# A change to a kernel

A Trainium2 kernel in Tile. Each change is traced through the code before it is run; then its result is given, and at the end why.

## The inputs

From the reference program:

~~~python
D_MODEL = 1024
BATCH = 1
SEQ = 128
DEPTH = 1
DEC_BATCH = 1
DEC_SEQ = 1024
PAST_LEN = 128
GRID_W = 64
N_DIR = 2
RWKV_HEADS = 8
RWKV_HEAD_DIM = 64
RWKV_WIDTH = RWKV_HEADS * RWKV_HEAD_DIM
DECAY_LORA = 64
ICLR_LORA = 64
GATE_LORA = 128
MLSTM_HEADS = 4
MLSTM_HEAD_DIM = 128
MLSTM_WIDTH = MLSTM_HEADS * MLSTM_HEAD_DIM
MLSTM_CHUNK = 64
D_FF = 2816
RMS_EPS = 1e-6
RWKV_GN_EPS = 64e-5
MLSTM_GN_EPS = 1e-5
DECAY_SCALE = 0.606531
RWKV_COLS = 3 * RWKV_WIDTH + N_DIR * DECAY_LORA + N_DIR * ICLR_LORA + GATE_LORA
MLSTM_COLS = 4 * MLSTM_WIDTH + 2 * N_DIR * MLSTM_HEADS
GATE_COLS = 2 * D_MODEL
IN_COLS = RWKV_COLS + MLSTM_COLS + GATE_COLS
kernel_name = 'bidir_rwkv7_mlstm_prefix_dit_step'
_first_inputs = setup_inputs
_narrow_inputs = setup_inputs
~~~

The reference program's inputs, by name, type and shape:

~~~text
x_prompt: float32 [1, 128, 1024]
x_sample: float32 [1, 1024, 1024]
c: float32 [1, 1024]
state_rwkv: float32 [1, 1, 2, 8, 64, 64]
state_mlstm_C: float32 [1, 1, 2, 4, 128, 128]
state_mlstm_n: float32 [1, 1, 2, 4, 128]
state_mlstm_m: float32 [1, 1, 2, 4]
c_ctx: float32 [1024]
ada_w: float32 [1, 1024, 6144]
ada_b: float32 [1, 6144]
norm_g: float32 [1, 4, 1024]
w_in: float32 [1, 1024, 6032]
rwkv_mu: float32 [1, 1920]
rwkv_w0: float32 [1, 2, 512]
rwkv_w_up: float32 [1, 2, 64, 512]
rwkv_a0: float32 [1, 2, 512]
rwkv_a_up: float32 [1, 2, 64, 512]
rwkv_g_up: float32 [1, 128, 512]
rwkv_kk_scale: float32 [1, 512]
rwkv_k_a: float32 [1, 512]
rwkv_r_k: float32 [1, 8, 64]
rwkv_lnx_g: float32 [1, 512]
rwkv_lnx_b: float32 [1, 512]
mlstm_conv: float32 [1, 3, 3, 1024]
mlstm_gate_b: float32 [1, 2, 2, 4]
mlstm_gn_g: float32 [1, 512]
w_branch_rwkv: float32 [1, 512, 1024]
w_branch_mlstm: float32 [1, 512, 1024]
w_out: float32 [1, 1024, 1024]
ffn_up: float32 [1, 1024, 5632]
ffn_conv: float32 [1, 3, 3, 2816]
ffn_conv_b: float32 [1, 2816]
ffn_down: float32 [1, 2816, 1024]
~~~

## The kernel

This version passes the check below. Parts that the changes do not touch are left out, as marked.

~~~python
from contextlib import ExitStack
import numpy as np
import concourse.bass as bass
import concourse.tile as tile
from concourse import mybir
F32 = mybir.dt.float32
F32R = mybir.dt.float32r
AF = mybir.ActivationFunctionType
ALU = mybir.AluOpType
PSUM = bass.MemoryType.PSUM
DRAM = bass.MemoryType.DRAM
T = 1152
NB = 9
G3 = 384
D = 1024
LC = 64
# ... lines 17 to 21 left out
PARAM_ROWS = [
    ("ada_b", 48), ("norm_g", 32), ("rwkv_mu", 15), None, ("rwkv_w0", 8), ("rwkv_a0", 8), ("rwkv_kk_scale", 4),
    ("rwkv_k_a", 4), ("rwkv_r_k", 4), ("rwkv_lnx_g", 4), ("rwkv_lnx_b", 4), ("mlstm_gn_g", 4), ("mlstm_conv", 72),
    ("ffn_conv", 198), ("ffn_conv_b", 22),
]
def conv_taps(v, raw, acc, w):
    img = raw[:, 128:T].rearrange("p (r c) -> p r c", c=64)
    out = acc[:, 128:T].rearrange("p (r c) -> p r c", c=64)
    for i in (-1, 0, 1):
        for j in (-1, 0, 1):
# ... lines 32 to 38 left out
            if i == 0:
                o = acc[:, max(0, -j):128 - max(0, j)]
                v.scalar_tensor_tensor(o, raw[:, max(0, j):128 - max(0, -j)], wt, o, op0=ALU.mult, op1=ALU.add)
# ... lines 42 to 44 left out
def _body(tc, ctx, A, O, dbg, stop):
    nc = tc.nc
    class Ordered:
        def __init__(self, eng):
            self.eng, self.on = eng, False
        def __getattr__(self, name):
            f = getattr(self.eng, name)
            return (lambda *a, **k: tc.keep_in_program_order(f(*a, **k))) if self.on else f
    v, s, gp, pe, sy = (Ordered(e) for e in (nc.vector, nc.scalar, nc.gpsimd, nc.tensor, nc.sync))
    pdma, adma, wdma = gp.dma_start, s.dma_start, s.dma_start
    def dma(*a):
        return sy.dma_start(*a)
    def pinned(it):
        for e in (v, s, gp, sy):
            e.on = True
        next(it)
        for e in (v, s, gp, sy):
            e.on = False
    dpool = ctx.enter_context(tc.tile_pool(name="dram", bufs=1, space=DRAM))
    def dram(name, shape):
        if name in dbg:
            return dbg[name]
        return dpool.tile(list(shape), F32, name=name)
    def pool(name, bufs, stack=None):
        return (stack or ctx).enter_context(tc.tile_pool(name=name, bufs=bufs))
# ... lines 70 to 73 left out
    def banks(**kw):
        pst[0].close()
        pst[0] = ExitStack()
        for nm, n in kw.items():
            rings[nm] = pst[0].enter_context(tc.tile_pool(name=nm, bufs=n, space=PSUM))
    def psg(shape, name="pg"):
        return rings["pg"].tile(shape, F32, tag="pg", name=name)
    def pss(shape, name="ps"):
        return rings["ps"].tile(shape, F32, tag="ps", name=name)
    def psf(shape, name="pf"):
        return rings["pf"].tile(shape, F32, tag="pf", name=name)
    ctx.callback(lambda: pst[0].close())
    banks(pg=3, ps=5)
    def xrows(b):
        return A["x_prompt"][0] if b == 0 else A["x_sample"][0][128 * (b - 1):128 * b]
    KRd = dram("KRd", [2, NCH, 4, 128, 128])
    BKd = dram("BKd", [2, NCH, 4, 128, 128])
    Vd = dram("Vd", [2, T, 4, 64])
    Ad = dram("Ad", [2, 288, 1024])
    Xtd = dram("Xtd", [2, 288, 1024])
    Xnd = dram("Xnd", [2, 288, 1024])
    bond = dram("bond", [4, 128, T])
    sgdd = dram("sgdd", [128, T])
    yrd = dram("yrd", [4, 128, T])
    qkd = dram("qkd", [NB, 128, 8, 128])
    vmd = dram("vmd", [NB, 128, 4, 128])
    sod = dram("sod", [NB, 128, 4, 128])
# ... lines 101 to 107 stand in the diff
    x1d = dram("x1d", [NB, 128, D])
    grd = dram("grd", [2, 2, D])
    wp = pool("wp", 2)
    zsc = ExitStack()
    zst = [pool("zst", 3, zsc)]
    st0 = ExitStack()
# ... lines 114 to 120 left out
    def load_x(b):
        xt = xp.tile([128, D], F32, name="xt", tag="xt", bufs=NB)
        dma(xt, xrows(b))
        xts.append(xt)
    ident = cst.tile([128, 128], F32, name="ident")
    gp.memset(ident, 0.0)
    gp.affine_select(ident, ident, pattern=[[-1, 128]], compare_op=ALU.not_equal, fill=1.0, base=0,
                     channel_multiplier=1)
    sel = cst.tile([128, 2], F32, name="sel")
    gp.memset(sel, 0.0)
    for j in range(4):
        gp.affine_select(sel, sel, pattern=[[-1, 2]], compare_op=ALU.not_equal, fill=1.0, base=-32 * j,
                         channel_multiplier=1)
    eps6 = cst.tile([128, 1], F32, name="eps6")
    gp.memset(eps6, 1e-6)
    mhalf = cst.tile([128, 8], F32, name="mhalf")
    gp.memset(mhalf, -0.5)
# ... lines 138 to 140 left out
    def load_params(b0, b1, dma_, row):
        rows = {b: row[:, 128 * (b - b0):128 * (b - b0) + 128] for b in range(b0, b1)}
        gp.memset(row[:, 0:128 * (b1 - b0)], 0.0)
        pos = 0
        for item in PARAM_ROWS:
            if item is None:
# ... lines 147 to 151 left out
            src = ap.rearrange(f"{ax} -> ({ax})").rearrange("(b p) -> b p", p=128)
            off[nm] = pos
            done = 0
            while done < n:
                b, r = divmod(pos, 128)
                m = min(n - done, 128 - r)
                if b0 <= b < b1:
                    dma_(rows[b][r:r + m, :], src[done:done + m])
                done += m
# ... lines 161 to 166 left out
    load_params(0, 1, pdma, prow.tile([128, 128], F32, name="prow"))
    prow2 = prow.tile([128, 384], F32, name="prow2")
    def P(nm, i=0, n=1):
        return par[:, off[nm] + i:off[nm] + i + n]
    ones = cst.tile([128, 128], F32, name="ones")
    gp.memset(ones, 1.0)
    blk = cst.tile([128, 128], F32, name="blk")
    gp.memset(blk, 0.0)
    gp.memset(blk[0:64, 0:64], 1.0)
    gp.memset(blk[64:128, 64:128], 1.0)
    msk = cst.tile([128, 2, 128], F32, name="msk")
    gp.memset(msk, 1.0)
    for h in range(2):
        r = slice(64 * h, 64 * h + 64)
        for d in range(2):
            for inc in range(2):
                sgn = 1 if d == 0 else -1
                gp.affine_select(msk[r, d, 64 * inc:64 * inc + 64], msk[r, d, 64 * inc:64 * inc + 64],
                                 pattern=[[sgn, 64]], compare_op=ALU.is_ge, fill=0.0,
# ... lines 186 to 192 left out
    def mod_cols(c0, n, na, aw_, rowpool, ps_):
        rows = []
        for c in range(c0, c0 + n, 512):
# ... lines 196 to 206 left out
            rows.append(row)
# ... lines 208 to 212 left out
        v.tensor_tensor(modT[:, b0:b0 + nb, :], pt,
                        P("ada_b", b0, nb).unsqueeze(2).to_broadcast([128, nb, 2]), op=ALU.add)
    def ng(i):
        return P("norm_g", 8 * i, 8).unsqueeze(2).to_broadcast([128, 8, 2])
    def make_scale(name, blk0, i, plus):
        t_ = cst.tile([128, 8, 2], F32, name=name)
        v.scalar_tensor_tensor(t_, modT[:, blk0:blk0 + 8, :], plus, ng(i), op0=ALU.add, op1=ALU.mult)
        return t_
    def rows_out(i, src):
        for c in range(2):
            dma(grd[i, c].rearrange("(k p) -> p k", p=128), src[:, :, c])
    def rows_in(i, tiles):
        for c, t_ in enumerate(tiles):
            dma(t_, grd[i, c:c + 1, :].to_broadcast([128, D]))
# ... lines 227 to 241 left out
    def mods1b(f, row):
# ... lines 243 to 245 left out
        v.tensor_tensor(modT[:, f:f + 9:8, :], pt, par[:, off["ada_b"] + f:off["ada_b"] + f + 9:8].unsqueeze(2)
                        .to_broadcast([128, 2, 2]), op=ALU.add)
        v.scalar_tensor_tensor(sc1[:, f, :], modT[:, 8 + f, :], 1.0, P("norm_g", f).to_broadcast([128, 2]),
                               op0=ALU.add, op1=ALU.mult)
    def rstd_of(src, dst, eps, n):
        s.activation(dst, src, AF.Sqrt, bias=eps[:src.shape[0]], scale=1.0 / n)
        v.reciprocal(dst, dst)
    ssx = crp.tile([128, NB], F32, name="ssx")
    def norm_x(g):
        g3 = slice(3 * g, 3 * g + 3)
        for b in range(3 * g, 3 * g + 3):
            sq = xp.tile([128, D], F32, name="sq", tag="sq", bufs=2)
            if g == 1:
                v.scalar_tensor_tensor(sq, xts[b], 1.0, xts[b], op0=ALU.mult, op1=ALU.mult,
                                       accum_out=ssx[:, b:b + 1])
            else:
                s.activation(sq, xts[b], AF.Square, accum_out=ssx[:, b:b + 1])
# ... lines 263 to 265 left out
    def mod_x(g, fs=range(8)):
        for f in fs:
# ... lines 268 to 273 left out
            for a, b, c in ((0, 1, 0), (1, 3, 1)) if g == 0 else ((0, 3, 1),):
# ... lines 275 to 277 left out
                else:
                    s.activation(hf[:, a:b], pt[:, a:b], AF.Identity, scale=sc1[:, f, c:c + 1],
                                 bias=sh1[:, f, c:c + 1])
            hf = hf.rearrange("p a b -> p (a b)")
            hi, lo = (AS[g][:, i, f] for i in range(2))
            if dve:
                s.activation(hi, hf, AF.Copy)
            else:
                v.tensor_copy(hi, hf)
            (gp if f in (2, 5) else v).tensor_tensor(lo, hf, hi.bitcast(F32), op=ALU.subtract)
# ... lines 288 to 299 stand in the diff
        else:
            hi = pool_.tile([128, nk, ncol], F32R, name="whi", tag=tag + "hi", bufs=bufs)
            lo = pool_.tile([128, nk, ncol], F32R, name="wlo", tag=tag + "lo", bufs=bufs)
# ... lines 303 to 308 stand in the diff
    def mm_split(out, wt, at, nk):
        i, last = 0, 3 * nk - 1
        for (hw, ha) in PARTS:
            for k in range(nk):
                pe.matmul(out, wt(hw, k), at(ha, k), start=(i == 0), stop=(i == last))
                i += 1
    def gemm_part(w2, g, evac, ncol=128, nk=8, ps_=None):
        pt = (ps_ or psg)([128, G3])
        mm_split(pt[:ncol], lambda h, k: w2[h][:, k, :], lambda h, k: AS[g][:, h, k, :], nk)
        evac(g, pt)
    def gemm_block(src, evac, nk=8, ncol=128, ps_=None):
        w2 = split_w([kp(src)], nk, ncol)
        for g in range(3):
            gemm_part(w2, g, evac, ncol, nk, ps_)
    w_in = A["w_in"][0]
# ... lines 324 to 326 left out
    v.tensor_scalar(hmu, P("rwkv_mu", 0, 15), 0.5, None, op0=ALU.mult)
    v.tensor_scalar(omu, P("rwkv_mu", 0, 15), -1.0, 1.0, op0=ALU.mult, op1=ALU.add)
    oka = cst.tile([128, 4], F32, name="oka")
    SEG = ((0, 128), (128, T))
    def zr_evac(i, raw, dst):
        def evac(g, pt):
            s.activation(raw[:, G3 * g:G3 * g + G3], pt, AF.Copy)
            s.activation(dst[:, G3 * g:G3 * g + G3], pt, AF.Identity, scale=omu[:, i:i + 1])
        return evac
    def zr_shift(i, raw, dst):
        for a, b in SEG:
            v.scalar_tensor_tensor(dst[:, a + 1:b], raw[:, a:b - 1], hmu[:, i:i + 1], dst[:, a + 1:b],
                                   op0=ALU.mult, op1=ALU.add)
            v.scalar_tensor_tensor(dst[:, a:b - 1], raw[:, a + 1:b], hmu[:, i:i + 1], dst[:, a:b - 1],
                                   op0=ALU.mult, op1=ALU.add)
    def zr_block(i, dst):
        raw = stage()
        gemm_block(w_in[:, 128 * i:128 * i + 128], zr_evac(i, raw, dst))
        zr_shift(i, raw, dst)
# ... lines 346 to 348 left out
    rws = [xp.tile([128, T], F32, name=f"raw{i}") for i in (12, 13)]
    twd, zad = stage(), stage()
    first = [(split_w([kp(w_in[:, 128 * i:128 * i + 128])], 8, 128), zr_evac(i, raw, x))
             for i, raw, x in zip((12, 13), rws, (twd, zad))]
    rows.append(mods1(1))
    norm_x(0)
    pts = [psg([128, G3]) for _ in first]
    for f in range(9):
# ... lines 357 to 363 left out
        if f < 6:
            rows.append(mods1(f + 2))
# ... lines 366 to 368 left out
        if f == 2:
            for b in range(6, NB):
# ... lines 371 to 373 left out
        for (w2, _), pt in zip(first, pts):
            for i, (hw, ha) in enumerate(PARTS):
                pe.matmul(pt, w2[hw][:, f - 1, :], AS[0][:, ha, f - 1, :], start=(f == 1 and i == 0),
                          stop=(f == 8 and i == 2))
    for (_, ev), pt in zip(first, pts):
        ev(0, pt)
    for g in range(1, 3):
        mod_x(g)
        for w2, ev in first:
            gemm_part(w2, g, ev)
    load_params(1, 4, pdma, prow2)
    for i, raw, x in zip((12, 13), rws, (twd, zad)):
        zr_shift(i, raw, x)
# ... lines 387 to 399 left out
    gp.memset(rst, 1.0)
    gp.memset(rst[:, :, 0:1], 0.0)
    def stack(x, name):
        xs = []
        for d in range(2):
# ... lines 405 to 408 left out
            xs.append(xd)
        return xs
    v.tensor_scalar(oka, P("rwkv_k_a", 0, 4), -1.0, 1.0, op0=ALU.mult, op1=ALU.add)
# ... lines 412 to 414 left out
    sgd = stage()
# ... lines 416 to 418 left out
    def solve(r, d, e, spare=None):
        NI = 96
        q = slice(NI * r, NI * r + NI)
        edma = pdma if e is gp else dma
        Lf = sp.tile([NI, 1024], F32, name="La", tag="L", bufs=3)
        Xf = sp.tile([NI, 1024], F32, name="Lb", tag="L", bufs=3) if spare is None else spare[:NI, :1024]
# ... lines 425 to 430 left out
        for j in range(31) if d == 0 else range(31, 0, -1):
# ... lines 432 to 434 left out
            e.tensor_tensor(t3, L[:, j, i].unsqueeze(2).to_broadcast([NI, n, m]),
                            X[:, j:j + 1, c].to_broadcast([NI, n, m]), op=ALU.mult)
# ... lines 437 to 455 left out
    def zm_o(f):
        so = stage()
# ... lines 458 to 474 left out
    def zm_qk(f):
        raw = stage()
# ... lines 477 to 490 left out
    FILL = [[(zm_o, 0), (zm_qk, 0), (zm_gates, 0), (zm_qk, 1)],
# ... lines 492 to 495 left out
    for p in range(4):
        pc = slice(128 * p, 128 * p + 128)
        wraw = stage()[:, 0:512]
        wup = [pp.tile([128, 4, 128], F32R, name=f"wup{i}", tag=f"wup{i}") for i in range(2)]
        for i, nm in enumerate(("rwkv_w_up", "rwkv_a_up")):
# ... lines 501 to 513 left out
        sq = pp.tile([128, T], F32, name="sqk", tag="zmisc")
        s.activation(sq, kt, AF.Square, scale=P("rwkv_kk_scale", p))
        for g in range(3):
            gs = slice(G3 * g, G3 * g + G3)
            pt = pss([128, G3], "ptss")
            pe.matmul(pt, blk, sq[:, gs], start=True, stop=True)
            v.tensor_scalar(kk[:, gs], pt, 1e-24, None, op0=ALU.max)
        s.activation(kk, kk, AF.Ln)
        s.activation(kk, kk, AF.Exp, scale=-0.5)
        v.scalar_tensor_tensor(kk, kt, P("rwkv_kk_scale", p), kk, op0=ALU.mult, op1=ALU.mult)
        kds = pp.tile([128, T], F32, name="kds", tag="kds")
        rf = rst.rearrange("p c t -> p (c t)")
        for d in range(2):
            Am = pp.tile([128, NCH, LC], F32, name="Am", tag="zmisc")
            cs_ = pp.tile([128, T], F32, name="cs", tag="cs")
            at_ = pp.tile([128, T], F32, name="at", tag="at")
            for g in range(3):
# ... lines 531 to 534 left out
                s.activation(cs_[:, gs], pt, AF.Sigmoid, bias=P("rwkv_w0", 4 * d + p))
# ... lines 536 to 538 left out
                s.activation(at_[:, gs], pt, AF.Sigmoid, bias=P("rwkv_a0", 4 * d + p))
            for g in range(3):
# ... lines 541 to 551 left out
                s.activation(KR[:, :, 1, :], cs, AF.Exp, scale=-DECAY)
                s.activation(cs, cs, AF.Exp, scale=DECAY)
                e0 = LC - 1 if d == 0 else 0
                f0 = 0 if d == 0 else LC - 1
                for n, c, st in wl_pos(d, g):
                    v.tensor_copy(WL[:, n, d, p:p + 1] if st is None else WL[:, n, d, p:p + 1][:, ::st],
# ... lines 558 to 565 left out
                v.tensor_scalar(kx, at, P("rwkv_k_a", p), oka[:, p:p + 1], op0=ALU.mult, op1=ALU.add)
# ... lines 567 to 590 left out
            elif p > 0:
                solve(p - 1, d, gp)
            if d == 0:
                fill = iter(FILL[p])
                fn, f = next(fill)
                fn(f)
        vst = pp.tile([128, NB, 128], F32, name="vst", tag="zmisc")
# ... lines 598 to 605 left out
        v.scalar_tensor_tensor(kds, rt, P("rwkv_r_k", p), kds, op0=ALU.mult, op1=ALU.mult)
# ... lines 607 to 609 left out
            pe.matmul(pt, blk, kds[:, gs], start=True, stop=True)
            v.tensor_tensor(vt[:, gs], pt, vt[:, gs], op=ALU.mult)
        dma(bond[p], vt)
        for fn, f in fill:
            fn(f)
    stp.close()
# ... lines 616 to 631 stand in the diff
                    pe.matmul(pt, w2s[f][hw][:, k, :], AS[g][:, ha, k, :], start=(n == 0), stop=(n == 23))
                    if n == 11:
                        yield
                s.activation(sg[:, G3 * g:G3 * g + G3], pt, AF.Tanh, scale=0.5)
                if g == 2:
                    adma(sgz[f], sg)
                yield
# ... lines 639 to 645 stand in the diff
    yhp = pool("yh", 1, mpc)
    ysum = yhp.tile([128, NCH, 4, 64], F32, name="ysum", tag="yh")
    mk = pool("mk", 1, mpc)
# ... lines 649 to 654 stand in the diff
    ABs = [[ysp.tile([128, 4, 2, LC], F32, name=f"AB{d}{i}") for i in range(2)] for d in range(2)]
    for d in range(2):
        for i in range(2):
            v.memset(TTs[d][i], 0.0)
            for h in range(2):
                gp.memset(ABs[d][i][64 - 64 * h:128 - 64 * h, :, h, :], 0.0)
    cp = pool("scan", 2, cpc)
# ... lines 662 to 664 left out
    def new_suv(n):
        suv = cp.tile([128, 2, 2, 2, 4, LC], F32, name="suv", tag="suv", bufs=2)
        for d in range(2):
            c = ORDER[n][d]
            for h in range(2):
                r = slice(64, 128) if h == 0 else slice(0, 64)
                src = Vd[h, c * LC:c * LC + LC].rearrange("t p n -> t (p n)")
                pdma(suv[r, d, h].rearrange("t x p n -> t x (p n)"),
                     src.unsqueeze(1).to_broadcast([64, 2, 4 * LC]))
# ... lines 674 to 679 left out
    def init_state(st, suv):
        if st is None:
            for h in range(2):
                gp.memset(suv[64 * h:64 * h + 64, :, h, 0], 0.0)
# ... lines 684 to 688 left out
        for h in range(2):
            hr = slice(64 * h, 64 * h + 64)
            v.tensor_copy(suv[hr, :, h, 0], pt[hr])
    class Front:
        pass
# ... lines 694 to 700 stand in the diff
        q.BK = cp.tile([128, 4, 128], F32, name="BKs", tag="BKs")
        dma(q.BK, BKd[d, c].rearrange("p k n -> k p n"))
        q.TT = TTs[d][n % 2]
        q.AB = ABs[d][n % 2]
        q.XN = cp.tile([128, 4, 32], F32, name="XN", tag="XN", bufs=4)
# ... lines 706 to 708 left out
        for h in range(2):
# ... lines 710 to 712 left out
            pdma(q.XN[64 * h + f0:64 * h + f0 + 32], xn[:, c, h, d].rearrange("p s t -> s p t"))
        return q
    def scores(n, d, q):
        f0 = 32 * d
        f1 = 32 - f0
        sc_ = [psf([128, 4, 128], f"psc{h}") for h in range(2)]
        for p, h, hr in HP:
            pe.matmul(sc_[h][:, p, :], q.BK[hr, p, :], q.KA[hr, p, h, :], start=True, stop=True)
        pt = psf([128, 4, 128], "pbk")
        for p in range(4):
            pe.transpose(pt[:, p, :], q.BK[:, p, :], ident)
        q.A0 = cp.tile([128, 4, 32], F32, name="A0", tag="A0")
        for h in range(2):
            hr = slice(64 * h, 64 * h + 64)
            orr = slice(64 - 64 * h, 128 - 64 * h)
            a0 = 64 * h + f0
            s.activation(q.A0[a0:a0 + 32], sc_[h][a0:a0 + 32, :, f1:f1 + 32], AF.Copy)
            v.tensor_tensor(q.KA[orr, :, h, :], sc_[h][orr], msk[orr, d:d + 1, :].to_broadcast([64, 4, 128]),
                            op=ALU.mult)
            v.tensor_tensor(q.AB[hr, :, h, :], sc_[h][hr, :, 64:128],
                            msk[hr, d:d + 1, 64:128].to_broadcast([64, 4, 64]), op=ALU.mult)
        q.BT = cp.tile([128, 4, 128], F32, name="BT", tag="BT", bufs=3)
        s.activation(q.BT, pt, AF.Copy)
    def merge(qs):
        HT = cp.tile([128, 4, 32], F32, name="HT", tag="HT")
        pt = psf([128, 4, 32], "pmh")
        for d, q in enumerate(qs):
# ... lines 740 to 744 left out
        yield
        pt = psf([128, 4, 32], "pmt")
        for d, q in enumerate(qs):
# ... lines 748 to 752 left out
        for d, q in enumerate(qs):
            f1 = 32 - 32 * d
            for h in range(2):
                a0 = 64 * h + 32 * d
                s.activation(q.TT[a0:a0 + 32, :, h, f1:f1 + 32], pt[a0:a0 + 32], AF.Copy, scale=-1.0)
        yield
    def back(n, qs, suv, suv_next, parts):
        pt = pss([128, 2, 4, LC], "pP")
        for d, q in enumerate(qs):
            for p, h, hr in HP:
                pe.matmul(pt[hr, d, p, :], q.KA[:, p, h, 0:64], suv[:, d, h, 0, p, :], start=True, stop=True)
        Pm = cp.tile([128, 2, 4, LC], F32, name="Pm", tag="Pm", bufs=1)
        s.activation(Pm, pt, AF.Copy, scale=-1.0)
        next(parts)
        pt = pss([128, 2, 4, LC], "pU")
        for d, q in enumerate(qs):
# ... lines 769 to 772 left out
        next(parts)
        pn = pss([128, 2, 4, LC], "pN")
        for d, q in enumerate(qs):
            for p, h, hr in HP:
                pe.matmul(pn[hr, d, p, :], q.BT[:, p, 64 * h:64 * h + 64], suv[:, d, h, 1, p, :],
                          start=True, stop=True)
        sn = cp.tile([128, 2, 4, LC], F32, name="sn", tag="sn2", bufs=1)
        for h in range(2):
            hr = slice(64 * h, 64 * h + 64)
# ... lines 782 to 787 stand in the diff
                pe.matmul(py[hr, d, p, :], q.KA[:, p, h, 64:128], suv[:, d, h, 0, p, :], start=True, stop=False)
                pe.matmul(py[hr, d, p, :], q.AB[:, p, h, :], suv[:, d, h, 1, p, :], start=False, stop=True)
        for d in range(2):
            c = ORDER[n][d]
            if c not in seen:
# ... lines 793 to 796 left out
        next(parts)
        return sn
    def finish_ctx(sn):
        pt = pss([128, 2, 4, 64], "pfs")
        for d in range(2):
            for p, h, hr in HP:
                pe.matmul(pt[hr, d, p, :], sn[hr, d, p, :], ident[hr, hr], start=True, stop=True)
        so = rp.tile([128, 2, 4, 64], F32, name="so", tag="yt")
        v.tensor_copy(so, pt)
        for d in range(2):
            dma(O["s_rwkv"][0, 0, d].rearrange("(p h) i j -> (h i) p j", h=2), so[:, d])
    gup = rp.tile([128, 512], F32, name="gup", bufs=1)
    dma(gup, A["rwkv_g_up"][0])
    def rpost(b):
        bs = slice(128 * b, 128 * b + 128)
        y = ysum[:, 2 * b:2 * b + 2].rearrange("t c p n -> t (c p) n")
        sgd = rp.tile([128, 128], F32, name="sgd2", tag="sgd2", bufs=2)
        dma(sgd, sgdd[:, bs])
        mu = rp.tile([128, 8], F32, name="ymu", tag="ymu", bufs=2)
        v.tensor_reduce(mu, y, axis=mybir.AxisListType.X, op=ALU.add)
        v.tensor_scalar(mu, mu, -1.0 / 64, None, op0=ALU.mult)
# ... lines 818 to 833 stand in the diff
        pt = psf([128, 4, 128], "pgt")
        for c in range(2):
            for p in range(4):
                for h in range(2):
# ... lines 838 to 848 stand in the diff
    def gates():
        gi = mg.tile([128, 128], F32, name="gi")
        gf = mg.tile([128, 128], F32, name="gf")
        gp.memset(gi, 0.0)
        gp.memset(gf, 0.0)
        for d in range(2):
            for t_, o in ((gi, 0), (gf, 8)):
                dma(t_[64 * d:64 * d + 36], gtd[o + 4 * d:o + 4 * d + 4].rearrange("h (c t) -> (h c) t", t=128))
        yield
        bb = mg.tile([128, 128], F32, name="bb")
        v.scalar_tensor_tensor(bb, gf, -1.0, gf, op0=ALU.mult, op1=ALU.max)
        s.activation(bb, bb, AF.Exp, scale=-1.0)
        s.activation(bb, bb, AF.Ln, bias=ones[:, 0:1])
# ... lines 862 to 864 left out
        GG = mg.tile([128, 128], F32, name="GG")
# ... lines 866 to 876 left out
        yield
        rrs, m0s = [], []
        for d in range(2):
            rr = mg.tile([4, NB, 2], F32, name=f"rr{d}")
            dma(rr, red[d].rearrange("(h c) x -> h c x", c=NB))
            rrs.append(rr)
            m0 = mg.tile([4, 1], F32, name=f"m0{d}")
            dma(m0, A["state_mlstm_m"][0, 0, d].unsqueeze(1))
            m0s.append(m0)
        yield
        for d, (rr, m0) in enumerate(zip(rrs, m0s)):
            mm = mg.tile([4, NB + 2], F32, name=f"mm{d}")
            mpv = mg.tile([4, NB], F32, name=f"mpv{d}")
            v.tensor_scalar(mm[:, 0:1], rr[:, 0, 1:2], 0.0, rr[:, 0, 0:1], op0=ALU.max, op1=ALU.add)
            dma(O["s_m"][0, 0, d].unsqueeze(1), mm[:, 0:1])
            gp.memset(mpv[:, 0:1], 0.0)
# ... lines 893 to 902 left out
        gp.memset(mc, 0.0)
        for d in range(2):
            dma(mc[64 * d:64 * d + 36], mpd[d].rearrange("h c -> (h c)").unsqueeze(1))
        yield
        mx = mg.tile([128, 1], F32, name="mx")
        v.tensor_tensor(mx, mc, bG[:, 1:2], op=ALU.max)
        Ms = GG
        v.tensor_scalar(Ms, GG, mc, None, op0=ALU.max)
        em = bb
        v.tensor_tensor(em, bb, Ms, op=ALU.add)
        s.activation(em, em, AF.Exp, scale=-1.0)
        LSC = -0.5 * float(np.log(128.0))
        mcs = mg.tile([128, 1], F32, name="mcs")
        v.tensor_scalar(mcs, mc, LSC, None, op0=ALU.add)
        it = lf
        s.activation(it, Ms, AF.Exp, scale=-1.0, bias=mcs)
        dc = mg.tile([128, 1], F32, name="dc")
        v.tensor_tensor(dc, mc, mx, op=ALU.subtract)
# ... lines 921 to 928 stand in the diff
            pt = psf([128, 128], "pgt")
            pe.transpose(pt, t_, ident)
            if i == 0:
                v.tensor_scalar(o, pt, LSC, None, op0=ALU.add)
                v.tensor_scalar(gg, gg, mx, None, op0=ALU.subtract)
                s.activation(gg, gg, AF.Exp)
            else:
# ... lines 936 to 958 stand in the diff
    zq = zg_groups(list(range(NZ0, 16)))
    st0 = state_load()
    fr = {n: [loads(n, d) for d in range(2)] for n in range(2)}
    for d in range(2):
        scores(0, d, fr[0][d])
    for _ in merge(fr[0]):
# ... lines 965 to 988 stand in the diff
        return
    mp = pool("ms", 2, mpc)
    mf = pool("mf", 2, mpc)
    mbig = mf.tile([128, 2, 128], F32, name="mbig", bufs=1)
    gp.memset(mbig, 0.0)
    for d in range(2):
        sgn = 1 if d == 0 else -1
        gp.affine_select(mbig[:, d], mbig[:, d], pattern=[[sgn, 128]], compare_op=ALU.is_ge, fill=BIG,
                         base=0, channel_multiplier=-sgn)
    if stop == "yr":
        mpc.close()
        return
    banks(pg=2, ps=2, pf=2)
    h0 = mp.tile([128, 4, 128], F32, name="h0", tag="h0", bufs=1)
    hsum = []
    seen, Ss = set(), {}
    def hs_of(c):
        if c == 0:
            return h0
        if not hsum:
            hsum.append(yhp.tile([128, NB - 1, 4, 128], F32, name="hsum", tag="yh"))
        return hsum[0][:, c - 1]
    def pair(name):
        return pss([128, 2, 512], name)[:, :, 0:260].rearrange("p q (j n) -> p q j n", n=130)
    def cols(t_, d, c):
# ... lines 1014 to 1041 stand in the diff
                pe.matmul(pp_[:, h, :], q.qk[:, 4 + h, :], q.qk[:, h, :], start=True, stop=True)
            Ss[c] = mp.tile([128, 4, 128], F32, name="S", tag="S", bufs=8)
            s.activation(Ss[c], pp_, AF.Copy)
        pk = psf([128, 4, 128], "pmk")
        for h in range(4):
            pe.transpose(pk[:, h, :], q.qk[:, 4 + h, :], ident)
# ... lines 1048 to 1053 stand in the diff
        d, c = q.d, q.c
        CN2 = mp.tile([128, 4, 130], F32, name="CN", tag=f"CN{d}")
        gp.tensor_tensor(CN2[:, :, 0:129], CN[:, :, 0:129],
                         decb[:, 36 * d:36 * d + 36].rearrange("p (h c) -> p h c", c=NB)[:, :, c]
                         .unsqueeze(2).to_broadcast([128, 4, 129]), op=ALU.mult)
        pn = pair("pmN")
        for h in range(4):
            o = pn[:, h // 2, h % 2, 0:129]
            pe.matmul(o, q.MI[:, 0, h, :], q.vx[:, h, 0:129], start=True, stop=False)
            pe.matmul(o, q.MI[:, 1, h, :], CN[:, h, 0:129], start=False, stop=True)
        pc = pair("pmC")
        for h in range(4):
            pe.matmul(pc[:, h // 2, h % 2, 0:129], q.kw[:, h, :], q.vx[:, h, 0:129], start=True, stop=True)
        den = mp.tile([128, 2, 2], F32, name="den", tag="den")
        dn = pn[:, :, :, 128]
        v.tensor_tensor(den, dn, cols(gT[1], d, c).rearrange("p (q j) -> p q j", j=2), op=ALU.max)
# ... lines 1070 to 1072 left out
        if c not in seen:
            for h in range(4):
                s.activation(hs[:, h // 2, h % 2, :], pn[:, h // 2, h % 2, 0:128], AF.Copy,
                             scale=den[:, h // 2, h % 2:h % 2 + 1])
# ... lines 1077 to 1081 left out
                                       op0=ALU.mult, op1=ALU.add)
        C4 = CN2.rearrange("p (q j) n -> p q j n", j=2)[:, :, :, 0:129]
        v.tensor_tensor(C4, pc[:, :, :, 0:129], C4, op=ALU.add)
        return CN2
    def mfinish(c):
        h3 = hs_of(c)
# ... lines 1088 to 1103 stand in the diff
            pe.transpose(pt[:, h, :], h3[:, h, :], ident)
# ... lines 1105 to 1110 stand in the diff
        CN = mp.tile([128, 4, 130], F32, name="CN", tag=f"CN{d}")
        if cn is None:
            gp.memset(CN, 0.0)
            return CN
        pt = psf([128, 4, 128], "pmi")
        for h in range(4):
# ... lines 1117 to 1122 left out
    def state_loads(d):
        cn = mf.tile([128, 4, 128], F32, name="cn0", tag="sqm")
        adma(cn, A["state_mlstm_C"][0, 0, d].rearrange("h v k -> v h k"))
        nr = mf.tile([4, 128], F32, name="nr0", tag="nr0")
        adma(nr, A["state_mlstm_n"][0, 0, d])
        return cn, nr
    def state_out(d, CN):
# ... lines 1130 to 1132 left out
        co = mf.tile([128, 4, 128], F32, name="co", tag="sqm")
        v.tensor_copy(co, pt)
        dma(O["s_C"][0, 0, d].rearrange("h v k -> v h k"), co)
        pt = psf([4, 128], "pmo2")
        pe.transpose(pt, CN[:, :, 128], ident)
        no = mf.tile([4, 128], F32, name="no", tag="nr0")
        v.tensor_copy(no, pt)
        dma(O["s_n"][0, 0, d], no)
# ... lines 1141 to 1157 stand in the diff
        done = c in seen
        CNs[d] = mback(qs[i], CNs[d])
# ... lines 1160 to 1187 stand in the diff
    mpc.close()
    zsc.close()
    zst[0] = pool("zst3", 3, zsc)
    with tc.tile_pool(name="br", bufs=1) as bp, tc.tile_pool(name="brl", bufs=2) as bl:
        ys = [bp.tile([128, 2, 4, T], F32R, name="y2" + nm) for nm in "mr"][::-1]
        def load_y(y2, src, dma_):
            for k in range(4):
                dma_(y2[:, 1, k].bitcast(F32), src[k])
                s.activation(y2[:, 0, k], y2[:, 1, k].bitcast(F32), AF.Copy)
                v.tensor_tensor(y2[:, 1, k], y2[:, 1, k].bitcast(F32), y2[:, 0, k].bitcast(F32), op=ALU.subtract)
        load_y(ys[0], yrd, pdma)
        fill(80)
        load_y(ys[1], ymd, dma)
        banks(pg=5, ps=3)
        wb = (A["w_branch_rwkv"][0], A["w_branch_mlstm"][0])
        for f in range(8):
            w2 = split_w([kp(w[:, 128 * f:128 * f + 128]) for w in wb], 8, 128)
            mod_cols(128 * (16 + 3 * f), 384, 128,
                     lambda: stage()[:, 0:D].rearrange("p (k n) -> p k n", k=8), bl, pss)
            sgs = []
            for i in range(2):
                t_ = bl.tile([128, T], F32, name=f"sg{i}", tag="sg", bufs=3)
                dma(t_, sgz[8 * i + f])
                sgs.append(t_)
            for g in range(3):
# ... lines 1213 to 1218 left out
                gp.tensor_tensor(m, m, sgs[1][:, gs], op=ALU.add)
                s.activation(AS[g][:, 0, f, :], m, AF.Copy, scale=0.5)
# ... lines 1221 to 1232 left out
    def modulate(pool, xh, b, scale, shift, AS):
        g, o = divmod(b, 3)
        c = 0 if b == 0 else 1
        for q in range(2):
# ... lines 1237 to 1241 left out
            for j in range(4):
                f = 4 * q + j
                if b == NB - 1 and j % 2:
                    s.activation(hf[:, j, :], pt[:, j, :], AF.Identity, scale=scale[:, f, c:c + 1],
                                 bias=shift[:, f, c:c + 1])
                else:
                    v.tensor_scalar(hf[:, j, :], pt[:, j, :], scale[:, f, c:c + 1], shift[:, f, c:c + 1],
# ... lines 1249 to 1252 left out
            (v if b == NB - 1 else gp).tensor_tensor(lo, hf, hi.bitcast(F32), op=ALU.subtract)
    with tc.tile_pool(name="wo", bufs=1) as wop, tc.tile_pool(name="wot", bufs=2) as wt:
        gr = rows_in(0, [wop.tile([128, D], F32, name=f"grow{c}") for c in range(2)])
        wo2 = [split_w([A["w_out"][0][128 * k:128 * k + 128].unsqueeze(1)], 1, D, wop, f"wo{k}", 1) for k in range(8)]
        def wo_mm(pts, blocks):
            for k in range(8):
                for b in blocks:
                    g, o = divmod(b, 3)
                    for q in range(2):
                        for i, (ha, hw) in enumerate(((0, 0), (0, 1), (1, 0))):
# ... lines 1263 to 1265 left out
        for blocks in ((0, 1),) + tuple((b,) for b in range(2, NB)):
            pts = {b: [psg([128, 512], "pwo") for q in range(2)] for b in blocks}
            wo_mm(pts, blocks)
            for b in blocks:
# ... lines 1270 to 1274 left out
                for q in range(2):
                    pt = pts[b][q]
                    s.activation(ob[:, 512 * q:512 * q + 512], pt, AF.Square, accum_out=ss[:, q:q + 1])
# ... lines 1278 to 1284 left out
                s.activation(ob, xt, AF.Square, accum_out=s2)
# ... lines 1286 to 1297 left out
    with tc.tile_pool(name="fa", bufs=1) as fa:
        acc = fa.tile([128, NB, D], F32, name="facc")
        with tc.tile_pool(name="ff", bufs=NG + 1) as fp, tc.tile_pool(name="fc", bufs=1) as fc, \
                tc.tile_pool(name="wd", bufs=NG + 1) as wdp:
            uas = {}
            def up_act(i):
                raw = fc.tile([128, T], F32, name="uraw", tag="uraw")
                ua = fc.tile([128, T], F32, name="ua", tag="ua")
                def evac(g, pt):
                    gs = slice(G3 * g, G3 * g + G3)
                    s.activation(raw[:, gs], pt, AF.Copy)
                    s.activation(ua[:, gs], pt, AF.Identity, scale=P("ffn_conv", 22 * 4 + i),
                                 bias=P("ffn_conv_b", i))
                gemm_block(up[:, 128 * i:128 * i + 128], evac)
                conv_taps(v, raw, ua, lambda t: P("ffn_conv", 22 * t + i))
# ... lines 1313 to 1324 left out
            def out_norm(b):
                sq = fc.tile([128, D], F32, name="sq3", tag="uraw")
# ... lines 1327 to 1330 left out
                else:
                    for q in range(2):
                        qs = slice(512 * q, 512 * q + 512)
# ... lines 1334 to 1338 left out
            def out_sum(b, rs):
                x, y = x3[b // 3][:, b % 3, :], x3[b // 3][:, 3 + b % 3, :]
                out = O["y_prompt"][0] if b == 0 else O["y_sample"][0][128 * (b - 1):128 * b]
                for q in range(2):
                    qs = slice(512 * q, 512 * q + 512)
# ... lines 1344 to 1350 left out
            for r, idx in enumerate(ROUNDS):
                fs, wds = [], []
# ... lines 1353 to 1369 left out
                for b in range(NB):
                    bs = slice(128 * b, 128 * b + 128)
                    for q in range(2):
                        qs = slice(512 * q, 512 * q + 512)
# ... lines 1374 to 1397 left out
def kernel(**inputs):
# ... lines 1399 to 1402 left out
    for name in _INS:
        a = np.ascontiguousarray(inputs[name])
        arrays[f"in_{name}"] = a
        A[name] = nc.dram_tensor(f"in_{name}", a.shape, mybir.dt.from_np(a.dtype), kind="ExternalInput").ap()
# ... lines 1407 to 1411 left out
~~~

## The check

Each version is built for the chip and then run in the instruction-level simulator with its race detector on. The run must end, and the outputs must be finite and agree with the reference within bounds. A version can fail by a data race, a semaphore race, a deadlock, NaN or inf, wrong values, a read of memory that it has not written, or a refusal by the build. The simulator fills memory that was never written with NaN and refuses most reads of bytes that still belong to an earlier tile. Tile gives a tile its slot at its first write; tiles of one tag take their slots in the order in which the code first writes them, while other ready work may be reordered; a deadlock over slots is found when the kernel is built.

## Change 1, to the kernel above

~~~diff
--- before.py
+++ after.py
@@ -101,7 +101,7 @@
     gtd = dram("gtd", [16, T])
     red = dram("red", [2, 36, 2])
     mpd = dram("mpd", [2, 4, NB])
-    Mrd = dram("Mrd", [2, 2, 36, 128])
+    Mrd = dram("Mrd", [2, NB, 2, 4, 128])
     dcd = dram("dcd", [2, 36])
     ymd = dram("ymd", [4, 128, T])
     sgz = dram("sgz", [16, 128, T])
@@ -288,12 +288,14 @@
     def stage():
         return zst[0].tile([128, T], F32, name="zraw", tag="zraw")
     nsplit = [0]
-    def split_w(srcs, nk, ncol, pool_=None, tag="w", bufs=2):
+    def load_w(srcs, nk, ncol):
         raw = wp.tile([128, nk, ncol], F32, name="wraw", tag="wlo", bufs=4)
         n = nk // len(srcs)
         for i, src in enumerate(srcs):
             (dma if nsplit[0] < 3 else wdma)(raw[:, n * i:n * i + n], src)
         nsplit[0] += 1
+        return raw
+    def split_raw(raw, nk, ncol, pool_=None, tag="w", bufs=2):
         if pool_ is None:
             hi = wp.tile([128, nk, ncol], F32R, name="whi", tag="whi", bufs=2)
             lo = wp.tile([128, nk, ncol], F32R, name="wlo", tag="wlo", bufs=4)
@@ -303,6 +305,8 @@
         s.activation(hi, raw, AF.Copy)
         v.tensor_tensor(lo, raw, hi.bitcast(F32), op=ALU.subtract)
         return hi, lo
+    def split_w(srcs, nk, ncol, *a):
+        return split_raw(load_w(srcs, nk, ncol), nk, ncol, *a)
     def kp(src):
         return src.rearrange("(k p) n -> p k n", p=128)
     PARTS = ((0, 0), (0, 1), (1, 0))
@@ -616,16 +620,21 @@
     if stop in ("prep", "sol"):
         return
     def zg_groups(fs):
-        w2s = {}
+        w2s, raws = {}, {}
         def load(f):
-            w2s[f] = split_w([kp(w_in[:, 3984 + 128 * f:4112 + 128 * f])], 8, 128)
+            raws[f] = load_w([kp(w_in[:, 3984 + 128 * f:4112 + 128 * f])], 8, 128)
+        def split(f):
+            w2s[f] = split_raw(raws.pop(f), 8, 128)
         for i, f in enumerate(fs):
             if f not in w2s:
                 load(f)
+                split(f)
             sg = stage()
             for g in range(3):
-                if g == 1 and i + 1 < len(fs):
+                if g == 0 and i + 1 < len(fs):
                     load(fs[i + 1])
+                if g == 2 and i + 1 < len(fs):
+                    split(fs[i + 1])
                 pt = psg([128, G3])
                 ops = [(h, k) for h in PARTS for k in range(8)]
                 for n, ((hw, ha), k) in enumerate(ops):
@@ -639,7 +648,7 @@
     def fill(n):
         for _ in range(n):
             next(zq, None)
-    banks(pg=2, ps=3, pf=3)
+    banks(pg=1, ps=3, pf=4)
     zsc.close()
     zst[0] = pool("zst2", 2, zsc)
     mpc = ExitStack()
@@ -649,6 +658,7 @@
     gT = [mk.tile([128, 128], F32, name=f"gT{i}") for i in range(3)]
     decb = mk.tile([128, 72], F32, name="decb")
     rp = pool("rpost", 1, mpc)
+    hp = pool("hp", 4, mpc)
     cpc = ExitStack()
     ysp = pool("ysp", 1, cpc)
     TTs = [[ysp.tile([128, 4, 2, LC], F32, name=f"TT{d}{i}") for i in range(2)] for d in range(2)]
@@ -694,7 +704,7 @@
     def loads(n, d):
         c = ORDER[n][d]
         q = Front()
-        q.KA = cp.tile([128, 4, 2, 128], F32, name="KA", tag="KA", bufs=4)
+        q.KA = hp.tile([128, 4, 2, 128], F32, name="KA", tag="KA")
         for h in range(2):
             hr = slice(64 * h, 64 * h + 64)
             dma(q.KA[hr, :, h, :], KRd[d, c, :, hr].rearrange("p k n -> k p n"))
@@ -782,6 +792,7 @@
             v.tensor_tensor(sn[hr], pn[hr], suv[hr, :, h, 0], op=ALU.add)
             wl = WL[hr, n].unsqueeze(3).to_broadcast([64, 2, 4, LC])
             v.tensor_tensor(sn[hr] if suv_next is None else suv_next[hr, :, h, 0], sn[hr], wl, op=ALU.mult)
+        next(parts)
         py = pss([128, 2, 4, LC], "pY")
         for d, q in enumerate(qs):
             for p, h, hr in HP:
@@ -818,16 +829,16 @@
         v.tensor_tensor(y, y, mu.unsqueeze(2).to_broadcast([128, 8, 64]), op=ALU.add)
         sq = rp.tile([128, 8, 64], F32, name="sqy", tag="bon")
         s.activation(sq, y, AF.Square)
+        yield
         va = rp.tile([128, 8], F32, name="yva", tag="yva", bufs=2)
         v.tensor_reduce(va, sq, axis=mybir.AxisListType.X, op=ALU.add)
         v.tensor_scalar(va, va, 1.0 / 64, 64e-5, op0=ALU.mult, op1=ALU.add)
         gp.tensor_tensor(va, va, mhalf, op=ALU.pow)
-        v.tensor_tensor(y, y, va.unsqueeze(2).to_broadcast([128, 8, 64]), op=ALU.mult)
-        yield
         bon = rp.tile([128, 4, 128], F32, name="bon", tag="bon")
         pdma(bon, bond[:, :, bs].rearrange("p c t -> c p t"))
-        for p in range(4):
-            s.activation(bon[:, p, :], bon[:, p, :], AF.Identity, bias=P("rwkv_lnx_b", p))
+        yield
+        v.tensor_tensor(y, y, va.unsqueeze(2).to_broadcast([128, 8, 64]), op=ALU.mult)
+        yield
         pgg = psf([128, 4, 128], "pgg")
         for p in range(4):
             pe.matmul(pgg[:, p, :], gup[:, 128 * p:128 * p + 128], sgd, start=True, stop=True)
@@ -838,11 +849,14 @@
                     hr = slice(64 * h, 64 * h + 64)
                     pe.matmul(pt[hr, p, 64 * c:64 * c + 64], y[hr, 4 * c + p, :], ident[hr, hr],
                               start=True, stop=True)
+        for p in range(4):
+            s.activation(bon[:, p, :], bon[:, p, :], AF.Identity, bias=P("rwkv_lnx_b", p))
         yt = rp.tile([128, 4, 128], F32, name="yt", tag="yt")
         for p in range(4):
             v.scalar_tensor_tensor(yt[:, p, :], pt[:, p, :], P("rwkv_lnx_g", p), bon[:, p, :], op0=ALU.mult,
                                    op1=ALU.add)
         v.tensor_tensor(yt, pgg, yt, op=ALU.mult)
+        yield
         pdma(yrd[:, :, bs].rearrange("p c t -> c p t"), yt)
         yield
     mg = pool("mg", 1, cpc)
@@ -921,8 +935,9 @@
         s.activation(dc, dc, AF.Exp)
         for d in range(2):
             r = slice(64 * d, 64 * d + 36)
-            dma(Mrd[0, d], Ms[r])
-            dma(Mrd[1, d], it[r])
+            for x, t_ in enumerate((Ms, it)):
+                for h in range(4):
+                    dma(Mrd[d, :, x, h], t_[64 * d + NB * h:64 * d + NB * h + NB])
             dma(dcd[d].unsqueeze(1), dc[r])
         yield
         for i, (t_, o) in enumerate(zip((gg, em, gg), gT)):
@@ -936,23 +951,40 @@
                 v.tensor_copy(o, pt)
         dma(decb, dcd.rearrange("d r -> (d r)").unsqueeze(0).to_broadcast([128, 72]))
         yield
+    def slot():
+        while late:
+            next(late.pop())
+        if due:
+            r = due[0]
+            next(r)
+            left[0] -= 1
+            if left[0] == 0:
+                late.append(due.pop(0))
+                left[0] = 4
     def between(n):
         if n + 1 == len(ORDER):
-            for i in range(3):
-                if due:
-                    due.pop(0)()
-                fill(2)
+            for i in range(4):
+                slot()
+                if i != 2:
+                    fill(2)
                 yield
             return
         qs = fr[n + 1]
-        for d in range(2):
-            scores(n + 1, d, qs[d])
-            yield
+        scores(n + 1, 0, qs[0])
+        slot()
+        yield
+        scores(n + 1, 1, qs[1])
+        slot()
+        fill(1)
+        yield
         m = merge(qs)
         next(m)
-        if due:
-            due.pop(0)()
-        fill(2)
+        slot()
+        yield
+        if n == 2:
+            finish_ctx(ctx_sn[0])
+        slot()
+        fill(1)
         next(m)
         yield
     POST = {1: 0, 11: 4, 12: 5, 13: 3, 14: 6, 15: 2, 16: 7}
@@ -965,24 +997,36 @@
         pass
     suv = new_suv(0)
     init_state(None, suv)
-    gate, due = gates(), []
-    pe.on = True
+    gate, due, late, left, ctx_sn = gates(), [], [], [4], []
+    rest = (pe, v, s, gp, sy)
+    for e in rest:
+        e.on = True
+    first_m = []
     for n in range(len(ORDER)):
         nxt = None if n + 1 == len(ORDER) else new_suv(n + 1)
         if n == 1:
             init_state(st0, nxt)
         if n > 0 and n + 1 < len(ORDER):
             fr[n + 1] = [loads(n + 1, d) for d in range(2)]
+        if nxt is None:
+            qk0 = stage()[:, 0:1024].rearrange("p (a t) -> p a t", t=128)
+            dma(qk0, qkd[0])
+            for d in range(2):
+                MI = hp.tile([128, 2, 4, 128], F32, name="MI", tag="KA")
+                dma(MI, Mrd[d, 0].unsqueeze(0).to_broadcast([128, 2, 4, 128]))
+                first_m.append((qk0, MI))
         sn = back(n, fr.pop(n), suv, None if n == 1 else nxt, between(n))
         suv = nxt
         if n == 1:
-            due.append(lambda sn=sn: finish_ctx(sn))
+            ctx_sn.append(sn)
         if n in POST:
-            r = rpost(POST[n])
-            next(r)
-            due.append(lambda r=r: next(r))
+            due.append(rpost(POST[n]))
         if n in (3, 4, 5, 6, 8, 10):
-            pinned(gate)
+            next(gate)
+    for r in late:
+        next(r)
+    for e in rest[1:]:
+        e.on = False
     cpc.close()
     if stop == "scan":
         mpc.close()
@@ -1014,28 +1058,28 @@
         return t_[:, 64 * d:64 * d + 36].rearrange("p (h c) -> p h c", c=NB)[:, :, c]
     class Chunk:
         pass
-    def mload(d, c):
+    def mload(d, c, first=None):
         q = Chunk()
-        q.d, q.c, q.vx = d, c, None
+        q.d, q.c = d, c
+        q.vx = None
+        if first is not None:
+            q.qk, q.MI = first
+            return q
         q.qk = mp.tile([128, 8, 128], F32, name="qk", tag="qk", bufs=3)
         dma(q.qk, qkd[c])
-        q.MI = mp.tile([128, 2, 4, 128], F32, name="MI", tag="MI", bufs=4)
-        for x in range(2):
-            src = Mrd[x, d].rearrange("(h c) t -> h c t", c=NB)[:, c, :]
-            dma(q.MI[:, x], src.unsqueeze(0).to_broadcast([128, 4, 128]))
+        q.MI = hp.tile([128, 2, 4, 128], F32, name="MI", tag="KA")
+        dma(q.MI, Mrd[d, c].unsqueeze(0).to_broadcast([128, 2, 4, 128]))
         return q
-    def values(q, dma_):
-        q.vx = mp.tile([128, 4, 130], F32, name="vx", tag="vx", bufs=2)
-        dma_(q.vx[:, :, 0:128], vmd[q.c])
-        gp.memset(q.vx[:, :, 128:129], 1.0)
     def mfront(q):
         d, c = q.d, q.c
         dm, qi = q.MI[:, 0], q.MI[:, 1]
-        if q.vx is None:
-            values(q, dma)
+        if (d, c) == (1, 0):
+            q.vx = qs[0].vx
+        else:
+            q.vx = mp.tile([128, 4, 130], F32, name="vx", tag="vx", bufs=2)
+            dma(q.vx[:, :, 0:128], vmd[c])
+            gp.memset(q.vx[:, :, 128:129], 1.0)
         gp.tensor_tensor(dm, dm, mbig[:, d:d + 1, :].to_broadcast([128, 4, 128]), op=ALU.add)
-        for h in range(4):
-            s.activation(dm[:, h, :], dm[:, h, :], AF.Exp, scale=-1.0, bias=cols(gT[0], d, c)[:, h:h + 1])
         if c not in Ss:
             pp_ = psf([128, 4, 128], "pmP")
             for h in range(4):
@@ -1048,6 +1092,8 @@
         q.kw = mp.tile([128, 4, 128], F32, name="kw", tag="kw", bufs=2)
         for h in range(4):
             s.activation(q.kw[:, h, :], pk[:, h, :], AF.Copy, scale=cols(gT[2], d, c)[:, h:h + 1])
+        for h in range(4):
+            s.activation(dm[:, h, :], dm[:, h, :], AF.Exp, scale=-1.0, bias=cols(gT[0], d, c)[:, h:h + 1])
         v.tensor_tensor(dm, Ss[c], dm, op=ALU.mult)
         gp.tensor_tensor(qi, q.qk[:, 0:4, :], qi, op=ALU.mult)
     def mback(q, CN):
@@ -1088,16 +1134,18 @@
         mu = mf.tile([128, 4], F32, name="mu", tag="mu")
         v.tensor_reduce(mu, h3, axis=mybir.AxisListType.X, op=ALU.add)
         v.tensor_scalar(mu, mu, -1.0 / 128, None, op0=ALU.mult)
-        sq = mf.tile([128, 4, 128], F32, name="sqm", tag="sqm")
+        sq = mf.tile([128, 128], F32, name="sqm", tag="sqj", bufs=1)
         va = mf.tile([128, 4], F32, name="va", tag="va")
         for h in range(4):
-            s.activation(sq[:, h, :], h3[:, h, :], AF.Square, bias=mu[:, h:h + 1], accum_out=va[:, h:h + 1])
+            s.activation(sq, h3[:, h, :], AF.Square, bias=mu[:, h:h + 1], accum_out=va[:, h:h + 1])
+        yield
         v.tensor_scalar(va, va, 1.0 / 128, 1e-5, op0=ALU.mult, op1=ALU.add)
         gp.tensor_tensor(va, va, mhalf[:, 0:4], op=ALU.pow)
+        so = mf.tile([128, 4, 128], F32, name="som", tag="sqm")
+        dma(so, sod[c])
+        yield
         for h in range(4):
             v.tensor_scalar(h3[:, h, :], h3[:, h, :], mu[:, h:h + 1], va[:, h:h + 1], op0=ALU.add, op1=ALU.mult)
-        so = mf.tile([128, 4, 128], F32, name="som", tag="sqm")
-        dma(so, sod[c])
         yield
         pt = psf([128, 4, 128], "pmf")
         for h in range(4):
@@ -1105,6 +1153,7 @@
         for h in range(4):
             v.scalar_tensor_tensor(so[:, h, :], pt[:, h, :], P("mlstm_gn_g", h), so[:, h, :],
                                    op0=ALU.mult, op1=ALU.mult)
+        yield
         dma(ymd[:, :, 128 * c:128 * c + 128].rearrange("h p t -> p h t"), so)
         yield
     def state(d, cn=None, nr=None):
@@ -1141,17 +1190,19 @@
     MORD = [(0, 0)] + [(1 + i, 8 - i) for i in range(8)]
     SEQ = [(d, cc[d]) for cc in MORD for d in range(2)]
     CNs = [state(d) for d in range(2)]
-    qs = [mload(*dc) for dc in SEQ[0:3]]
-    for q in qs[0:2]:
-        values(q, pdma)
+    qs = [mload(*dc, first=x) for dc, x in zip(SEQ[0:2], first_m)]
+    for e in rest[1:]:
+        e.on = True
     sts = [state_loads(d) for d in range(2)]
+    qs.append(mload(*SEQ[2]))
     rps = [rpost(b) for b in (1, 8)]
+    mfront(qs[0])
     next(rps[0])
-    for q in qs[0:2]:
-        mfront(q)
-    next(rps[1])
+    mfront(qs[1])
+    next(rps[0])
     fill(2)
-    fins, half = [], []
+    next(rps[0])
+    old, new, stores = [], [], []
     for i, (d, c) in enumerate(SEQ):
         if i + 3 < len(SEQ):
             qs.append(mload(*SEQ[i + 3]))
@@ -1160,28 +1211,44 @@
         if i < 2:
             next(rps[i])
             sts[d] = state(d, *sts[d])
-        for m in half:
-            next(m)
-        half = fins[0:1]
-        del fins[0:1]
-        for m in half:
+        if i == 0:
+            next(rps[0])
+            next(rps[1])
+        for m in stores + old + new:
             next(m)
         if i + 2 < len(SEQ):
             mfront(qs[i + 2])
+        if i == 0:
+            next(rps[1])
+        for m in new:
+            next(m)
         fill(1)
-        if done:
-            fins.append(mfinish(c))
+        for m in old:
+            next(m)
+        stores, old, new = old, new, [mfinish(c)] if done else []
+        if i == 0:
+            next(rps[1])
         if i == 1:
+            next(rps[1])
             for e in range(2):
                 state_out(e, CNs[e])
             CNs = sts
-    for m in half:
+    for m in new:
         next(m)
-    for m in fins:
         next(m)
-        fill(2)
+    for m in old:
         next(m)
-    pe.on = False
+        fill(1)
+        next(m)
+    for m in stores + old:
+        next(m)
+    for m in new:
+        next(m)
+        fill(1)
+        next(m)
+        next(m)
+    for e in rest:
+        e.on = False
     if stop == "ym":
         mpc.close()
         return
~~~

### Trace

**1. The hunks, in order.**
- `Mrd` becomes `[2, NB, 2, 4, 128]`, indexed direction, chunk, x, head, t.
- `split_w` is divided into `load_w` and `split_raw`; tags `wlo` (4) and `whi` (2) are unchanged.
- `zg_groups` loads the next weights at g=0 and splits them at g=2.
- Banks go from 2/3/3 to pg=1, ps=3, pf=4.
- New pool `hp` (4 slots); `KA` moves into it, and `MI` shares its tag.
- `back` gains one `next(parts)`.
- `rpost` has its yields moved and added.
- `gates` writes `Mrd` per head.
- `slot` and `late` are new and `between` is rewritten; all five engine wrappers are pinned through the scan.
- The last scan step preloads `qk0` (tag `zraw`) and two `MI`.
- `mload`/`mfront`: `vx` is shared for chunk 0, and the Exp moves later.
- `mfinish`: `sq` gets its own tag `sqj`; `so` keeps `sqm`; there are five yields now.
- The mLSTM loop and its tail are rescheduled, with v, s, gp and sy pinned.

**2. `Mrd`.** The write is `dma(Mrd[d, :, x, h], t_[64 * d + NB * h:...+ NB])`, a [9, 128] source into [9, 128]. Rows are h-major with c inside, as in the old "(h c)". The read `Mrd[d, c]` is [2, 4, 128], broadcast to 128 partitions. x=0 is `Ms`, matching `dm = q.MI[:, 0]`; x=1 is `it`. The contents agree.

**3. Weights.** At g=0, `wlo` holds lo_f and raw_{f+1}; at g=2 it adds lo_{f+1}, so three of four. `whi` holds hi_f and hi_{f+1}, two of two, with f-1 finished. This fits.

**4. PSUM and half groups.** 1+3+4 is 8 banks. `fill(1)` can leave a `pg` tile open across scan work; an even count when `banks(pg=2, ps=2, pf=2)` closes the pool leaves none open. The printed scan gives 17 trips of 1+1 and a last trip of 2+2+2, which is 40. The old scan also gave 17·2+6 = 40. No half-finished tile crosses.

**5. `KA`/`MI` ring.** At n=17 the four slots hold the KA pairs of n=16 and n=17. `back(16)` has been issued, so the two MI take the n=16 slots. `mload(SEQ[2])` and, at i=0, `SEQ[3]` take the n=17 slots. At i=1 `SEQ[4]` takes the slot of MI 0, last read by `mback` at i=0. Every reader precedes the new writer.

**6. `qk0` in `zraw` (2 slots).** The six fills at n=17 advance six half groups, exactly one f, so only one newer `sg` receives its first write. The `fill(2)` after both `mfront` calls follows the last read of `qk0`. This closes.

**7. `rpost`.** Its yields follow Square, the `bon` load, the y multiply, the `yt` product, and the store. `left` = 4 stops at the fourth, and `late` then issues the store. `bon` (1 slot) is first written after `tensor_reduce(va, sq)`, so sq is already read. In the mLSTM prologue rps[0] gets three calls, then two at i=0: five in all. rps[1] gets one before its `slot`-like points at i=0, two more there, and two at i=1, also five; its `sq` comes after rps[0]'s `bon` was consumed. The order is sound.

**8. `finish_ctx` at n=2.** Does the single slot of `sn2` block? `back(2)` first writes sn on VectorE before its third `next(parts)`, while sn of n=1 is read by `finish_ctx` at the fourth. VectorE therefore waits for those matmuls. On TensorE they follow pY and the first half of merge. pY takes pP's bank and pfs takes pU's; the printed evacuation of pP and the position of pU's precede sn. The printed PE work up to there needs no VectorE result issued after sn. Lines 740-744 and 769-772 are left out. No cycle is visible.

**9. `mfinish` in the loop.** Its segments are:
- S1: squares.
- S2: va, then `dma(so, sod[c])`.
- S3: scale h3.
- S4: transposes and products.
- S5: `dma(ymd..., so)`.

`so` lives from S2 to S5 in `sqm`, and `mf = pool("mf", 2, mpc)` gives two slots. A chunk is done at i=1 and i=10 to 17; call the generators m1, m10..m17.

Middle trip i=13: `stores + old + new` runs m10 S5, m11 S3, m12 S1. `new` then runs m12 S2, with m11 and m12 live. `old` then runs m11 S4. Two tiles are live, and m10's was stored before m12's load. The loop fits.

**10. The last trip and the tail.** At i=17 the lists are stores=[m14], old=[m15], new=[m16]. The trip runs m14 S5, m15 S3, m16 S1, then m16 S2, then m15 S4. It ends with stores=[m15], old=[m16], new=[m17]. Both `sqm` slots are held: m15's `so` awaits its store and m16's awaits S3 to S5.

The tail begins `for m in new: next(m); next(m)`, which is m17 S1 and then S2. S2 issues `dma(so, sod[c])`, the first write of a third `sqm` tile. The store of m15 comes only at `for m in stores + old: next(m)`, after m16's S3 and S4.

Could the store move ahead of the load? Both go through `dma`, which returns `sy.dma_start(*a)`, looked up at each call. `for e in rest[1:]: e.on = True` has pinned `sy`, and it is released only after the tail by `for e in rest: e.on = False`. So `keep_in_program_order` holds m17's load ahead of m15's store on the sync queue. The load needs a slot that only that store, or m16's later store on the same queue, can release. The circle is closed.

**11. Can another slot serve?** The other `sqm` users, `cn0` and `co`, end at i=1, and `sq` has moved to `sqj`. The tag has no `bufs` override at `som`, so it stays at two. The unpinned aliases `pdma` and `adma` were taken while `on` was false, but neither is used for `so`.

**12. Fill count in the mLSTM part.** 2+18+1+1 is 22; the old was 2+18+2, also 22. Closing `zst2` meets the same position as before.

**13. Weighing.** Data layout, rings and banks elsewhere close. The tail asks for a third `sqm` tile while both slots wait for stores queued behind it on the pinned sync queue. It holds on every schedule that respects the pinning, and slot deadlocks are found when the kernel is built, so it should precede any numerical result. The forecast is a deadlock in scheduling.

Verdict before the run: it deadlocks (chance of passing: 5 in 100).

### Result

The version deadlocked.

~~~text
DeadlockException: Deadlock detected!
Tile som_12254 (needed by I-12255, InstDMACopy from kernel.py::52) is waiting for a slot of tag 'sqm' of pool 'mf' (bufs=2); all of that tag's slots are held by som_12149, som_12218.
Tile whi_12789 (needed by I-12791, InstActivation from kernel.py::305) is waiting for a slot of tag 'whi' (without tag= or offset=, a tile's tag is its name) of pool 'wp' (bufs=2); all of that tag's slots are held by whi_12505, whi_12647.
Tile zraw_12652 (needed by I-12653, InstDMACopy from kernel.py::56) is waiting for a slot of tag 'zraw' (without tag= or offset=, a tile's tag is its name) of pool 'zst3' (bufs=3); all of that tag's slots are held by zraw_12510, zraw_12520, zraw_12530.
If the tiles on a line above must be live at the same time, raise bufs= for their tag or give some of them another tag.
  line 1475, in kernel: with tile.TileContext(nc) as tc:
~~~

## Trying a fix

Step 10 found this fault. `som_12254` is m17's `so`; `som_12149` and `som_12218`, of m15 and m16, hold both `sqm` slots of `mf`. The `whi` and `zraw` lines likely follow from it. The repair must issue m15's store before m17's load.

~~~diff
--- before.py
+++ after.py
@@ -1234,6 +1234,7 @@
                 state_out(e, CNs[e])
             CNs = sts
+    for m in stores + new:
+        next(m)
     for m in new:
-        next(m)
         next(m)
     for m in old:
@@ -1241,5 +1242,5 @@
         fill(1)
         next(m)
-    for m in stores + old:
+    for m in old:
         next(m)
     for m in new:
~~~

The tail now issues m15's store before m17's S2, so the load takes m15's slot while m16 keeps the other. m16 then stores once, and each of m15, m16 and m17 still gets five calls; the two `fill(1)` stay. No space is added. The risk left is a fault in left-out lines or a numerical or race fault that the build failure hid; the other rings close on the printed code. Chance of passing: 88 in 100.

The patched version passed the check.

The run confirms that writing m15's store before m17's load ends the deadlock, and that the whole version then passes; the patched version was not run on a chip. The patch cures the fault and adds no order beyond what two slots require. Apart from this move in the tail it keeps the change as it was. A third slot for `sqm`, as the message suggests, would also let m17's load go ahead of that store, if the space allows; that was not tried. The fills were not tested alone.

## Why change 1 failed

A load on a pinned queue cannot wait for a slot that only stores behind it on that queue release. The rule comes from `keep_in_program_order` and the two slots of `mf`. Before the change, the tail ran `for m in half:` to its store before `for m in fins:`, and `sy` was pinned only inside `pinned`.

On a chip. The build stops while the instructions are being ordered, so no program exists and nothing reaches a chip.

The trace in hindsight. Step 10 decided it: the lists after i=17, the two held slots and the pinned sync queue recount correctly. Step 9's middle trip recounts too, so only the tail breaks. Step 12's 22 fills hold, and the patched version keeps both `fill(1)` calls of the tail.

Step 8 rested partly on left-out lines in `merge` and `back`. That code is the same in the patched version, whose pass settles the doubt for the build and the simulator. The pass likewise bears out the other changes traced in steps 2 to 7, as far as the simulator goes. The trace named no second fault, and none appeared.

To carry over. When a software-pipelined loop gets new stages and its queues are pinned to program order, run the drain after the loop by hand: where a load and the store that frees its slot share a pinned queue, the store must be written before the load.
